# Rework of the hand-over from the expert-up and gate phase to the expert-down phase: SBUF overlay of the late buffers, opening of the PSUM accumulators, load order, and the schedule of the gate units

A Trainium2 kernel in raw Bass, reviewed for correctness before it was run.

## The reference

~~~python
import jax, jax.numpy as jnp
from jax import lax
import numpy as np
D_MODEL = 1024
BATCH = 1
SEQ = 512
DEPTH = 1
D_MIX = D_MODEL
D_ATTN = D_MIX // 2
N_ATTN_HEADS = 8
HEAD_DIM = D_ATTN // N_ATTN_HEADS
D_CONV = D_MIX - D_ATTN
CONV_WIDTH = 31
Q_BLOCK = 128
D_IN_PROJ = 3 * D_ATTN + N_ATTN_HEADS + 2 * D_CONV
N_KEYS = 128
N_EXPERTS = N_KEYS * N_KEYS
PEER_HEADS = 8
PEER_QUERY_DIM = 256
PEER_HALF = PEER_QUERY_DIM // 2
PEER_TOPK = 16
PEER_CHUNK = 128
D_PLE = 256
EPS = 1e-6
LN_EPS = 1e-5
kernel_name = "hymba_fox_conformer_peer_layer"
def rmsnorm(x, g, eps=EPS):
    xf = x.astype(jnp.float32)
    y = xf * lax.rsqrt(jnp.mean(xf * xf, axis=-1, keepdims=True) + eps)
    return (y * g.astype(jnp.float32)).astype(x.dtype)
def layernorm(x, g, b, eps=LN_EPS):
    xf = x.astype(jnp.float32)
    mu = jnp.mean(xf, axis=-1, keepdims=True)
    var = jnp.mean(jnp.square(xf - mu), axis=-1, keepdims=True)
    y = (xf - mu) * lax.rsqrt(var + eps)
    return (y * g.astype(jnp.float32) + b.astype(jnp.float32)).astype(x.dtype)
def forgetting_attention(q, k, v, logf):
    b, s, h, dh = q.shape
    scale = dh ** -0.5
    qh = q.transpose(0, 2, 1, 3)
    kh = k.transpose(0, 2, 1, 3)
    vh = v.transpose(0, 2, 1, 3)
    F = jnp.cumsum(logf.astype(jnp.float32), axis=1).transpose(0, 2, 1)
    outs = []
    for blk in range(s // Q_BLOCK):
        q0 = blk * Q_BLOCK
        end = q0 + Q_BLOCK
        qb = qh[:, :, q0:end]
        kb = kh[:, :, :end]
        vb = vh[:, :, :end]
        logits = jnp.einsum('bhqd,bhkd->bhqk', qb, kb).astype(jnp.float32) * scale
        logits = logits + F[:, :, q0:end, None] - F[:, :, None, :end]
        qpos = q0 + jnp.arange(Q_BLOCK)
        kpos = jnp.arange(end)
        mask = qpos[:, None] >= kpos[None, :]
        logits = jnp.where(mask[None, None], logits, jnp.finfo(jnp.float32).min)
        probs = jax.nn.softmax(logits, axis=-1)
        outs.append(jnp.einsum('bhqk,bhkd->bhqd', probs.astype(vb.dtype), vb))
    o = jnp.concatenate(outs, axis=2)
    return o.transpose(0, 2, 1, 3).reshape(b, s, h * dh)
def conformer_conv(a, g, conv_w, conv_b, ln_g, ln_b):
    u = a * jax.nn.sigmoid(g)
    y = lax.conv_general_dilated(
        u, conv_w.astype(u.dtype), window_strides=(1,), padding=[(CONV_WIDTH - 1, 0)],
        dimension_numbers=('NWC', 'WIO', 'NWC'), feature_group_count=D_CONV)
    y = y + conv_b.astype(y.dtype)
    y = layernorm(y, ln_g, ln_b)
    return jax.nn.silu(y)
def peer_ffn(xn, w_q, sub_keys1, sub_keys2, expert_u, expert_v):
    b, s, d = xn.shape
    qp = (xn @ w_q).reshape(b, s, PEER_HEADS, PEER_QUERY_DIM)
    q1, q2 = qp[..., :PEER_HALF], qp[..., PEER_HALF:]
    s1 = jnp.einsum('bshd,kd->bshk', q1, sub_keys1).astype(jnp.float32)
    s2 = jnp.einsum('bshd,kd->bshk', q2, sub_keys2).astype(jnp.float32)
    v1, i1 = lax.top_k(s1, PEER_TOPK)
    v2, i2 = lax.top_k(s2, PEER_TOPK)
    cand = (v1[..., :, None] + v2[..., None, :]).reshape(b, s, PEER_HEADS, PEER_TOPK * PEER_TOPK)
    vs, ic = lax.top_k(cand, PEER_TOPK)
    e1 = jnp.take_along_axis(i1, ic // PEER_TOPK, axis=-1)
    e2 = jnp.take_along_axis(i2, ic % PEER_TOPK, axis=-1)
    idx = e1 * N_KEYS + e2
    gates = jax.nn.softmax(vs, axis=-1)
    t = b * s
    n_sel = PEER_HEADS * PEER_TOPK
    xt = xn.reshape(t // PEER_CHUNK, PEER_CHUNK, d)
    it = idx.reshape(t // PEER_CHUNK, PEER_CHUNK, n_sel)
    gt = gates.reshape(t // PEER_CHUNK, PEER_CHUNK, n_sel).astype(xn.dtype)
    def chunk_fn(args):
        xc, ic_, gc = args
        act = jax.nn.gelu(jnp.einsum('ckd,cd->ck', expert_u[ic_], xc))
        return jnp.einsum('ck,ckd->cd', gc * act, expert_v[ic_])
    out = lax.map(chunk_fn, (xt, it, gt))
    return out.reshape(b, s, d)
def setup_inputs(seed: int = 0) -> dict:
    key = jax.random.key(seed)
    ks = jax.random.split(key, 24)
    f32 = jnp.float32
    nrm = lambda k, shape, sc: jax.random.normal(k, shape, f32) * sc
    gain = lambda k, shape: 1.0 + 0.05 * jax.random.normal(k, shape, f32)
    L = DEPTH
    return {
        "x": nrm(ks[0], (BATCH, SEQ, D_MODEL), 1.0),
        "p": nrm(ks[1], (DEPTH, BATCH, SEQ, D_PLE), 1.0),
        "ln_mix": gain(ks[2], (L, D_MODEL)),
        "w_in": nrm(ks[3], (L, D_MODEL, D_IN_PROJ), D_MODEL ** -0.5),
        "b_fgate": 2.0 + 0.5 * jax.random.normal(ks[4], (L, N_ATTN_HEADS), f32),
        "q_norm": gain(ks[5], (L, HEAD_DIM)),
        "k_norm": gain(ks[6], (L, HEAD_DIM)),
        "conv_w": nrm(ks[7], (L, CONV_WIDTH, 1, D_CONV), CONV_WIDTH ** -0.5),
        "conv_b": nrm(ks[8], (L, D_CONV), 0.02),
        "conv_ln_g": gain(ks[9], (L, D_CONV)),
        "conv_ln_b": nrm(ks[10], (L, D_CONV), 0.02),
        "attn_out_norm": gain(ks[11], (L, D_ATTN)),
        "conv_out_norm": gain(ks[12], (L, D_CONV)),
        "w_out": nrm(ks[13], (L, D_MIX, D_MODEL), D_MIX ** -0.5),
        "ln_ffn": gain(ks[14], (L, D_MODEL)),
        "w_peer_q": nrm(ks[15], (L, D_MODEL, PEER_HEADS * PEER_QUERY_DIM), D_MODEL ** -0.5),
        "sub_keys1": nrm(ks[16], (L, N_KEYS, PEER_HALF), PEER_HALF ** -0.5),
        "sub_keys2": nrm(ks[17], (L, N_KEYS, PEER_HALF), PEER_HALF ** -0.5),
        "expert_u": nrm(ks[18], (L, N_EXPERTS, D_MODEL), D_MODEL ** -0.5),
        "expert_v": nrm(ks[19], (L, N_EXPERTS, D_MODEL), PEER_HEADS ** -0.5),
        "ln_pl": gain(ks[20], (L, D_MODEL)),
        "w_pl_gate": nrm(ks[21], (L, D_MODEL, D_MODEL), D_MODEL ** -0.5),
        "w_pl_proj": nrm(ks[22], (L, D_PLE, D_MODEL), D_PLE ** -0.5),
    }
def reference(x, p, ln_mix, w_in, b_fgate, q_norm, k_norm, conv_w, conv_b, conv_ln_g, conv_ln_b,
              attn_out_norm, conv_out_norm, w_out, ln_ffn, w_peer_q, sub_keys1, sub_keys2,
              expert_u, expert_v, ln_pl, w_pl_gate, w_pl_proj):
    b, s, _ = x.shape
    h = x
    for i in range(DEPTH):
        xn = rmsnorm(h, ln_mix[i])
        z = xn @ w_in[i]
        o = 0
        q = z[..., o:o + D_ATTN]; o += D_ATTN
        k = z[..., o:o + D_ATTN]; o += D_ATTN
        v = z[..., o:o + D_ATTN]; o += D_ATTN
        f_logit = z[..., o:o + N_ATTN_HEADS]; o += N_ATTN_HEADS
        glu_a = z[..., o:o + D_CONV]; o += D_CONV
        glu_g = z[..., o:o + D_CONV]
        q = rmsnorm(q.reshape(b, s, N_ATTN_HEADS, HEAD_DIM), q_norm[i])
        k = rmsnorm(k.reshape(b, s, N_ATTN_HEADS, HEAD_DIM), k_norm[i])
        v = v.reshape(b, s, N_ATTN_HEADS, HEAD_DIM)
        logf = jax.nn.log_sigmoid(f_logit.astype(jnp.float32) + b_fgate[i].astype(jnp.float32))
        y_attn = forgetting_attention(q, k, v, logf)
        y_conv = conformer_conv(glu_a, glu_g, conv_w[i], conv_b[i], conv_ln_g[i], conv_ln_b[i])
        y = jnp.concatenate([rmsnorm(y_attn, attn_out_norm[i]),
                             rmsnorm(y_conv, conv_out_norm[i])], axis=-1)
        h = h + y @ w_out[i]
        h = h + peer_ffn(rmsnorm(h, ln_ffn[i]), w_peer_q[i], sub_keys1[i], sub_keys2[i],
                         expert_u[i], expert_v[i])
        gate = jax.nn.sigmoid(rmsnorm(h, ln_pl[i]) @ w_pl_gate[i])
        h = h + gate * (p[i] @ w_pl_proj[i])
    return h
_drawn_inputs = setup_inputs
def setup_inputs(seed=0):
    import zlib
    import numpy as np
    out = dict(_drawn_inputs(seed))
    spreads = {}
    factors = {'conv_ln_b': 3.472, 'ln_pl': 8.0}
    for name, (base, spread) in spreads.items():
        noise = np.random.default_rng([zlib.crc32(name.encode()), seed]).standard_normal(out[name].shape)
        drawn = base * np.exp(spread * noise) if base else spread * noise
        out[name] = __import__('jax').numpy.asarray(drawn.astype(out[name].dtype))
    for name, factor in factors.items():
        out[name] = (out[name] * factor).astype(out[name].dtype)
    return out
~~~

## The kernel before

This version passed the check below.

Parts that the change does not touch are left out, as marked.

~~~python
from contextlib import ExitStack
import concourse.bass as bass
from concourse import mybir
from concourse.alu_op_type import AluOpType as ALU
F32, F32R, BF16, U32 = mybir.dt.float32, mybir.dt.float32r, mybir.dt.bfloat16, mybir.dt.uint32
ACT = mybir.ActivationFunctionType
AX = mybir.AxisListType
P = 128
D = 1024
S = 512
TT = S // P
KC = D // P
DA = 512
CC = DA // P
H = 8
DH = DA // H
CW = 31
PH = 8
TOP = 16
NK = 128
PLE = 256
EPS, LN_EPS = 1e-6, 1e-5
NEG = -1e38
PROJ = 0
GLU = PROJ + PLE // P
FG = GLU + 2 * CC
QK = FG + 1
VV = QK + 2 * CC
WO = VV + CC
PQ = WO + KC
EU = PQ + 2 * PH
EV = EU + NK
GA = EV + NK
END = GA + KC
RING = 4
LEAD = 3
STEP = 16
CLEAD = 2
CHUNK = 32
GT = 4
GW = GT * CHUNK
UT = 4
UNITS = P // UT
UCHUNK = CHUNK // UT
URING = 4
C_LNMIX, C_LNFFN, C_LNPL, C_YG = 0, KC, 2 * KC, 3 * KC
C_QN = 4 * KC
C_KN = C_QN + 1
C_BF = C_KN + 1
C_CB = C_BF + 1
C_CW = C_CB + CC
C_END = C_CW + CC * CW
N_CONSTS = 26
def slot(s):
    return s % RING
def hybrid_layer(nc, x, pT, stream, cols, rows, keysT, out, act_dram, gate_dram):
    ctx = ExitStack()
    with ctx:
        def sb(name, shape, dt=F32):
            return ctx.enter_context(nc.sbuf_tensor(name, shape, dt))
        def sem(name):
            return ctx.enter_context(nc.semaphore(name))
# ... lines 63 to 81 left out
        ps = ctx.enter_context(nc.psum_tensor("ps", [P, 8, S], F32))
        front = ctx.enter_context(ExitStack())
        def fb(name, shape, dt=F32):
            return front.enter_context(nc.sbuf_tensor(name, shape, dt))
# ... lines 86 to 105 left out
        with ExitStack() as only_projection:
            def ob(name, shape, dt=F32):
                return only_projection.enter_context(nc.sbuf_tensor(name, shape, dt))
# ... lines 109 to 112 left out
        with ExitStack() as before_attention:
            def ob(name, shape, dt=F32):
                return before_attention.enter_context(nc.sbuf_tensor(name, shape, dt))
# ... lines 116 to 126 left out
        csg = fb("csg", [P, 2, DA])
        front.close()
        peer = ctx.enter_context(ExitStack())
        def eb(name, shape, dt=F32):
            return peer.enter_context(nc.sbuf_tensor(name, shape, dt))
        kT = eb("kT", [P, 2, NK])
        qp = eb("qp", [P, 2, S])
        hout = eb("hout", [P, RING, S])
        egb = eb("egb", [P, TT, 3, P])
        egs = eb("egs", [P, 3, P])
        egk = eb("egk", [P, 3, P])
        route = ctx.enter_context(ExitStack())
        def rb(name, shape, dt=F32):
            return route.enter_context(nc.sbuf_tensor(name, shape, dt))
# ... lines 141 to 145 left out
        i16f = rb("i16f", [P, PH, 2, TOP])
        cand = rb("cand", [P, PH // 2, TOP, TOP])
        cand2 = rb("cand2", [P, TOP * TOP])
        vs = rb("vs", [P, PH, TOP])
        ic = rb("ic", [P, PH, TOP], U32)
        ab = rb("ab", [P, 2, PH, TOP], U32)
        abf = rb("abf", [P, 2, PH, TOP])
        eq = rb("eq", [P, PH // 2, TOP, TOP])
        vd = rb("vd", [P, PH, TOP])
        vsum = rb("vsum", [P, PH])
        vrec = rb("vrec", [P, PH])
        route.close()
        gates = peer
        def rb(name, shape, dt=F32):
            return gates.enter_context(nc.sbuf_tensor(name, shape, dt))
        egT = rb("egT", [P, 3, P])
        key_t = rb("key_t", [P, 2, P], BF16)
        gate_t = rb("gate_t", [P, 3, P], BF16)
        gleft = rb("gleft", [P, P])
        iota4 = rb("iota4", [P, NK, UT], BF16)
        eq1 = rb("eq1", [P, 2, NK, UT], BF16)
        oh2 = rb("oh2", [P, URING, NK, UT], BF16)
        oh1 = rb("oh1", [P, URING, 3, NK, UT], BF16)
        gst = rb("gst", [P, 2, NK, CHUNK])
        peer.close()
        hq = sb("hq", [P, 2, GT, S])
        gq = sb("gq", [P, 2, S // CHUNK, GW])
        cf = sb("cf", [P, 2, S])
        chi = sb("chi", [P, 4, S], F32R)
        clo = sb("clo", [P, 4, S], F32R)
        zero = sb("zero", [P, S], BF16)
        sg = sb("sg", [P, 2, S])
        ov = sb("ov", [P, 4, S])
        p_in, col_in, row_in, key_in = (sem(n) for n in ("p_in", "col_in", "row_in", "key_in"))
        x_in = [sem(f"x_in{t}") for t in range(TT)]
        w_in = [sem(f"w_in{i}") for i in range(RING)]
        consts = sem("consts")
        qgain_done = sem("qgain_done")
        hi_done, lo_done = sem("hi_done"), sem("lo_done")
        mm_done = sem("mm_done")
        p_hi_done, p_lo_done = sem("p_hi_done"), sem("p_lo_done")
        pp_act, pp_dve = sem("pp_act"), sem("pp_dve")
        NORMS = ("x", "y", "h1", "h2")
        sq_done = {n: sem("sq_" + n) for n in NORMS}
        ms_done = {n: sem("ms_" + n) for n in NORMS}
# ... lines 191 to 209 left out
        h1_done, h2_done = sem("h1_done"), sem("h2_done")
        u_free = sem("u_free")
        qp_done, sc_mm, sc_done = sem("qp_done"), sem("sc_mm"), sem("sc_done")
        h_stored = [sem(f"h_stored{i}") for i in range(RING)]
        st_done, st_used, rt_a, vd_done, vexp_done, egb_done = (
            sem(n) for n in ("st_done", "st_used", "routing_steps", "vd_done", "vexp_done", "egb_done"))
        egs_done, eg_tr, egT_done, parts_done = (
            sem(n) for n in ("egs_done", "eg_tr", "egT_done", "parts_done"))
        iota4_done, eq1_done = sem("iota4_done"), sem("eq1_done")
        oh_done, g_mm, g_out = (sem(n) for n in ("oh_done", "g_mm", "g_out"))
        g_stored = [sem("g_stored0"), sem("g_stored1")]
        hq_in, gq_in = [sem("hq_in0"), sem("hq_in1")], [sem("gq_in0"), sem("gq_in1")]
        zero_done, acc_open = sem("zero_done"), sem("acc_open")
        cf_done, chi_done, clo_done = sem("cf_done"), sem("chi_done"), sem("clo_done")
        sg_done, sgp_pre, ov_done = sem("sg_done"), sem("sgp_pre"), sem("ov_done")
        out_done = [sem(f"out_done{i}") for i in range(4)]
        def wait(e, sm, value, g=None, per=STEP):
            e.wait_ge(sm, value if g is None else g * per + value)
        def turn(n, g, per=STEP):
            return n if g is None else g * per + n
        def split_hi(act, s, g=None):
            if s >= END:
                return
            wait(act, w_in[slot(s)], 16 * (s // RING + 1), g, 16 * STEP // RING)
            if s >= RING:
                wait(act, mm_done, s - RING + 1, g)
            act.activation(whi[:, slot(s)], raw[:, slot(s)], ACT.Copy).then_inc(hi_done, 1)
        def split_lo(dve, s, g=None):
            if s >= END:
                return
            wait(dve, hi_done, s + 1, g)
            dve.tensor_tensor(wlo[:, slot(s)], raw[:, slot(s)], whi[:, slot(s)], ALU.subtract).then_inc(lo_done, 1)
        def u_tile(pe, s, bank, g=None):
            wait(pe, lo_done, s + 1, g)
            wh = whi[:, slot(s)].rearrange("p (k c) -> p k c", k=KC)
            wl = wlo[:, slot(s)].rearrange("p (k c) -> p k c", k=KC)
            for k in range(KC):
                pe.matmul(ps[:, bank], wl[:, k], ahi[:, k], start=(k == 0), stop=False)
                pe.matmul(ps[:, bank], wh[:, k], alo[:, k], start=False, stop=False)
                last = pe.matmul(ps[:, bank], wh[:, k], ahi[:, k], start=False, stop=(k == KC - 1))
            last.then_inc(mm_done, 1)
        def v_tile(pe, s, a_hi, a_lo, first, final, g=None):
            wait(pe, lo_done, s + 1, g)
            for t in range(TT):
                tok = slice(t * P, (t + 1) * P)
                for n, (a, w) in enumerate(((a_lo, whi), (a_hi, wlo), (a_hi, whi))):
                    for half in range(2):
                        last = pe.matmul(ps[:, 2 * t + half], a[:, tok], w[:, slot(s), half * S:(half + 1) * S],
                                         start=(first and n == 0), stop=(final and n == 2))
            last.then_inc(mm_done, 1)
        def norm_src(name, t, g):
            if name == "y":
                return (att, yc)[g][:, t]
            return xs[:, t]
        def groups(name):
            return 2 if name == "y" else 1
        def width(name):
            return D // groups(name)
# ... lines 268 to 289 left out
        def norm_pe(pe, name, t):
            G = groups(name)
            for b in range(2):
                g = b if G == 2 else 0
                pe.wait_ge(diag_done[name], G * t + g + 1)
                for c in range(4):
                    col = c if G == 2 else 4 * b + c
                    last = pe.matmul(ps[:, 2 * t + b, c * P:(c + 1) * P],
                                     norm_src(name, t, g)[:, col * P:(col + 1) * P], diag[:, t, g],
                                     start=True, stop=True)
                last.then_inc(tr_done[name], 1)
        GAIN = {"x": C_LNMIX, "y": C_YG, "h1": C_LNFFN, "h2": C_LNPL}
# ... lines 302 to 313 left out
        def norm_act_hi(act, name, n):
            act.wait_ge(xf_done[name], n + 1)
            act.activation(norm_dst(ahi, n // 2, n % 2), xf[:, n % 2].rearrange("p (c t) -> p c t", c=4),
                           ACT.Copy).then_inc(nhi_done[name], 1)
        def norm_dve_lo(dve, name, n):
            dve.wait_ge(nhi_done[name], n + 1)
            dve.tensor_tensor(norm_dst(alo, n // 2, n % 2), xf[:, n % 2].rearrange("p (c t) -> p c t", c=4),
                              norm_dst(ahi, n // 2, n % 2), ALU.subtract).then_inc(nlo_done[name], 1)
        def norm_dve_split(dve, name):
            for n in range(2 * TT + 1):
                if n < 2 * TT:
                    norm_dve_gain(dve, name, n)
                if n >= 1:
                    norm_dve_lo(dve, name, n - 1)
        LN_AT = 20
        HEADS = [(q, h) for q in range(TT) for h in range(H)]
        def units(j):
            if not 4 <= j < STEP:
                return []
            first = [0, 2, 5, 8]
            i, turns = (j - 4) % 3, (j - 4) // 3
            return [8 * turns + u for u in range(first[i], first[i + 1])]
        block = ctx.enter_context(nc.Block())
        @block.sync
        def _(sp):
            def load(s, g=None):
                if s >= END:
                    return
                if s >= RING:
                    wait(sp, lo_done, s - RING + 1, g)
                sp.dma_start(raw[:, slot(s)], stream[turn(s, g)]).then_inc(w_in[slot(s)], 16)
            sp.dma_start(p_raw[:], pT).then_inc(p_in, 16)
            load(0)
            load(1)
            for t in range(TT):
                sp.dma_start(xs[:, t], x[t * P:(t + 1) * P, :]).then_inc(x_in[t], 16)
            sp.dma_start(colc[:], cols).then_inc(col_in, 16)
            sp.dma_start(lnrows[:], rows).then_inc(row_in, 16)
            for s in range(2, EU):
                load(s)
                if s == WO + 3:
                    sp.wait_ge(nlo_done["y"], 2 * TT)
                    sp.dma_start(kT[:], keysT).then_inc(key_in, 16)
            with sp.Fori(0, NK // STEP) as g:
                for j in range(STEP):
                    load(EU + j, g)
            def load_group(n, g=None):
                b = n % 2
                if g is None:
                    h_src, g_src = act_dram[GT * n:GT * n + GT], gate_dram[:, :, n * GW:(n + 1) * GW]
                else:
                    h_src = act_dram[bass.ds(g * STEP + GT * n, GT)]
                    g_src = gate_dram[:, :, bass.ds(g * (STEP * CHUNK) + n * GW, GW)]
                sp.dma_start(hq[:, b], h_src.rearrange("a p t -> p a t")).then_inc(hq_in[b], 16)
                sp.dma_start(gq[:, b], g_src.rearrange("c p n -> p c n")).then_inc(gq_in[b], 16)
            for s in range(EV, EV + RING):
                load(s)
            for i in range(RING):
                sp.wait_ge(h_stored[i], 16 * NK // RING)
            for b in range(2):
                sp.wait_ge(g_stored[b], 16 * S // CHUNK // 2)
            load_group(0)
            load_group(1)
            with sp.Fori(0, NK // STEP - 1) as g:
                for j in range(STEP):
                    load(EV + RING + j, g)
                    if j % GT == GT - 1:
                        wait(sp, cf_done, j + 1, g)
                        load_group(2 + j // GT, g)
            for s in range(EV + NK - STEP + RING, END):
                load(s)
                m = s - EV - RING
                if m % GT == GT - 1 and m // GT + 2 < NK // GT:
                    sp.wait_ge(cf_done, m + 1)
                    load_group(2 + m // GT)
            for n in range(2 * TT):
                t, half = n // 2, n % 2
                sp.wait_ge(ov_done, n + 1)
                sp.dma_start(out[t * P:(t + 1) * P, half * S:(half + 1) * S], ov[:, n % 4]).then_inc(out_done[n % 4], 16)
            for i in range(4):
                sp.wait_ge(out_done[i], 16 * 2 * TT // 4)
        @block.gpsimd
        def _(pool):
# ... lines 397 to 430 left out
            step(pool.iota(iota[:], pattern=[[1, P]], base=0, channel_multiplier=0,
                           allow_small_or_imprecise_dtypes=True))
            assert n[0] == N_CONSTS
        @block.scalar
        def _(act):
            def v_copy(n):
                act.wait_ge(v_tr, n + 1)
                act.activation(vt[:, :, n * P:(n + 1) * P], ps[:, 4 + n % 2].rearrange("p (t c) -> p t c", t=TT),
                               ACT.Copy).then_inc(vt_done, 1)
            act.wait_ge(p_in, 16)
            act.activation(p_hi[:], p_raw[:], ACT.Copy).then_inc(p_hi_done, 1)
            for s in range(2):
                split_hi(act, s)
# ... lines 444 to 453 left out
            for b in range(4):
                act.activation(pp[:, b // 2, (b % 2) * S:(b % 2 + 1) * S], ps[:, b], ACT.Copy).then_inc(pp_act, 1)
            for s in range(RING, GLU + LEAD):
                split_hi(act, s)
# ... lines 458 to 461 left out
            for s in range(GLU, WO):
# ... lines 463 to 480 left out
                elif s < VV:
# ... lines 482 to 485 left out
                    act.activation(sq[:, n % 2], ps[:, s % 2], ACT.Square).then_inc(sqk_done, 1)
                    act.activation(qk[:, n], ps[:, s % 2], ACT.Copy).then_inc(qkraw_done, 1)
                else:
                    n = s - VV
# ... lines 490 to 494 left out
                    if n >= 2:
                        act.wait_ge(v_tr, n - 1)
                    act.activation(vT[:, n % 2], ps[:, s % 2], ACT.Copy).then_inc(vT_done, 1)
                    if n >= 1:
                        v_copy(n - 1)
            v_copy(CC - 1)
            for i in range(len(HEADS) + 1):
# ... lines 502 to 518 left out
                if i >= 1:
# ... lines 520 to 524 left out
                    act.activation(pT_sb[:, (i - 1) % 2, :n], ps[:, 4 + (i - 1) % 2, :n],
                                   ACT.Copy).then_inc(pT_done, 1)
            for t in range(TT):
                act.wait_ge(att_done, 2 * t + 2)
# ... lines 529 to 548 left out
            for s in range(PQ, EU + 1):
                n = s - PQ
                if s < EU:
                    split_hi(act, s + LEAD)
                    act.wait_ge(mm_done, s + 1)
                    if n >= 2:
                        act.wait_ge(sc_mm, n - 1)
                    act.activation(qp[:, n % 2], ps[:, s % 2], ACT.Copy).then_inc(u_free, 1)
                if n >= 1:
                    act.wait_ge(sc_mm, n)
                    act.activation(sc[:, :, (n - 1) * NK:n * NK],
                                   ps[:, 2 + (n - 1) % 2].rearrange("p (t k) -> p t k", t=TT),
                                   ACT.Copy).then_inc(sc_done, 1)
            def gelu(n, g=None):
                wait(act, mm_done, EU + n + 1, g)
                if n >= RING:
                    wait(act, h_stored[n % RING], 16 * (n // RING), g, 16 * STEP // RING)
                act.activation(hout[:, n % RING], ps[:, (EU + n) % 2], ACT.Gelu_apprx_tanh).then_inc(u_free, 1)
                wait(act, u_free, 2 * PH + n + 1, g)
                act.dma_start(act_dram[turn(n, g)], hout[:, n % RING]).then_inc(h_stored[n % RING], 16)
            def routing_turn(it, g=None):
                if it >= 1:
                    wait(act, st_used, it, g, 1)
                act.activation(st[:], sc[:, turn(it, g, 1)].rearrange("p (h k) -> p h k", k=NK),
                               ACT.Copy).then_inc(st_done, 1)
                for j in range(STEP):
                    split_hi(act, EU + it * STEP + j + LEAD, g)
                    gelu(it * STEP + j, g)
                wait(act, vd_done, it + 1, g, 1)
                act.activation(vd[:], vd[:], ACT.Exp).then_inc(vexp_done, 1)
            act.wait_ge(sc_done, 2 * PH)
            routing_turn(0)
            with act.Fori(0, TT - 1) as g:
                routing_turn(1, g)
            def gate_turn(it, g=None):
                wait(act, egb_done, TT)
                if it >= 1:
                    wait(act, eg_tr, it, g, 1)
                act.activation(egs[:], egb[:, turn(it, g, 1)], ACT.Copy).then_inc(egs_done, 1)
                for j in range(STEP):
                    split_hi(act, EU + (TT + it) * STEP + j + LEAD, g)
                    gelu((TT + it) * STEP + j, g)
                    if j == 1:
                        wait(act, eg_tr, it + 1, g, 1)
                        if it >= 1:
                            wait(act, parts_done, 6 * it, g, 6)
                        act.activation(egT[:], ps[:, 6, 0:3 * P].rearrange("p (n t) -> p n t", n=3),
                                       ACT.Copy).then_inc(egT_done, 1)
                    for u in units(j):
                        k = UNITS * it + u
                        buf = (u // UCHUNK) % 2
                        wait(act, g_mm, k + 1, g, UNITS)
                        if u % UCHUNK == 0 and k >= 2 * UCHUNK:
                            wait(act, g_stored[buf], 16 * (k // UCHUNK // 2), g, 16 * P // CHUNK // 2)
                        tok = (u % UCHUNK) * UT
                        act.activation(gst[:, buf, :, tok:tok + UT].rearrange("p e t -> p t e"),
                                       ps[:, 2 + u % 4].rearrange("p (t e) -> p t e", t=UT),
                                       ACT.Copy).then_inc(g_out, 1)
                        if u % UCHUNK == UCHUNK - 1:
                            wait(act, g_out, k + 1, g, UNITS)
                            act.dma_start(gate_dram[turn(k // UCHUNK, g, P // CHUNK)],
                                          gst[:, buf].rearrange("p e t -> p (e t)")).then_inc(g_stored[buf], 16)
            gate_turn(0)
            with act.Fori(0, TT - 1) as g:
                gate_turn(1, g)
            def coef_hi(m, g=None):
# ... lines 615 to 617 left out
                if m >= 4:
                    wait(act, mm_done, EV + m - 3, g)
                act.activation(chi[:, m % 4], cf[:, m % 2], ACT.Copy).then_inc(chi_done, 1)
            def expert_v_turn(it, g=None):
                for j in range(STEP):
                    split_hi(act, EV + it * STEP + j + LEAD, g)
                    coef_hi(it * STEP + j + CLEAD, g)
            for b in range(2):
# ... lines 626 to 644 left out
            for n in range(2 * TT):
                if n >= 2:
                    act.wait_ge(ov_done, n - 1)
                act.activation(sg[:, n % 2], ps[:, n], ACT.Sigmoid).then_inc(sg_done, 1)
        @block.vector
        def _(dve):
# ... lines 651 to 762 left out
            for i in range(len(HEADS) + 2):
                if i < len(HEADS):
# ... lines 765 to 767 left out
                    dve.tensor_reduce(nmax[:, i:i + 1], ps[:, 2 + i % 2, :n], AX.X, ALU.max,
                                      negate=True).then_inc(max_done, 1)
                if i >= 2 and (i - 2) % 4 == 3:
                    heads_out((i - 2) // H, (i - 2) // 4 % 2)
# ... lines 772 to 799 left out
            def routing_turn(it, g=None):
# ... lines 801 to 845 left out
                if it >= 1:
                    wait(dve, egb_done, it, g, 1)
                for j in range(STEP):
                    split_lo(dve, EU + it * STEP + j + LEAD, g)
                    if j < PH:
                        last = top16(lambda r: v16[:, j, r], lambda r: i16[:, j, r], lambda r: st[:, 2 * j + r],
                                     [st2[:, 0], st2[:, 1]])
                        if j == PH - 1:
                            need(last)
                            dve.tensor_copy(i16f[:], i16[:]).then_inc(st_used, 1)
                    else:
                        h = j - PH
                        if h == 0:
# ... lines 859 to 878 left out
                dve.sem_clear(rt_a)
                dve.tensor_copy(egb[:, turn(it, g, 1)], egk[:]).then_inc(egb_done, 1)
            routing_turn(0)
            with dve.Fori(0, TT - 1) as g:
                routing_turn(1, g)
            dve.wait_ge(egb_done, TT)
            dve.tensor_copy(iota4[:], iota[:].unsqueeze(2).broadcast_to([P, NK, UT])).then_inc(iota4_done, 1)
            dve.wait_ge(iota4_done, 1)
            def key_and_gate_parts(it, g):
# ... lines 888 to 891 left out
                if it >= 1:
                    wait(dve, oh_done, UNITS * it, g, UNITS)
                dve.tensor_copy(key_t[:], egT[:, 0:2]).then_inc(parts_done, 1)
                step(2, dve.tensor_copy(gate_t[:, 0], egT[:, 2]))
# ... lines 896 to 899 left out
            def one_hot_rows(u, it, g):
                k = UNITS * it + u
                tok = slice(UT * u, UT * (u + 1))
                shape = [P, NK, UT]
                if k >= 2:
                    wait(dve, oh_done, k - 1, g, UNITS)
                dve.tensor_tensor(eq1[:, k % 2], iota4[:], key_t[:, 0, tok].unsqueeze(1).broadcast_to(shape),
                                  ALU.is_equal).then_inc(eq1_done, 1)
                if k >= URING:
                    wait(dve, g_mm, k - URING + 1, g, UNITS)
                dve.tensor_tensor(oh2[:, u % URING], iota4[:], key_t[:, 1, tok].unsqueeze(1).broadcast_to(shape),
                                  ALU.is_equal)
                wait(dve, eq1_done, k + 1, g, UNITS)
                dve.tensor_tensor(oh1[:, u % URING], eq1[:, k % 2].unsqueeze(1).broadcast_to([P, 3, NK, UT]),
                                  gate_t[:, :, tok].unsqueeze(2).broadcast_to([P, 3, NK, UT]),
                                  ALU.mult).then_inc(oh_done, 1)
            def gate_turn(it, g=None):
                for j in range(STEP):
                    split_lo(dve, EU + (TT + it) * STEP + j + LEAD, g)
                    if j == 2:
                        key_and_gate_parts(it, g)
                    for u in units(j + 1):
                        one_hot_rows(u, it, g)
            gate_turn(0)
            with dve.Fori(0, TT - 1) as g:
                gate_turn(1, g)
            def coef(m):
                b, e = (m // GT) % 2, m % GT
                return (hq[:, b, e].rearrange("p (c t) -> p c t", c=S // CHUNK),
                        gq[:, b, :, e * CHUNK:(e + 1) * CHUNK])
            def coef_make(m, g=None):
                if m >= NK:
                    return
                if m % GT == 0:
                    b, turns = (m // GT) % 2, STEP // GT // 2
                    wait(dve, hq_in[b], 16 * (m // GT // 2 + 1), g, 16 * turns)
                    wait(dve, gq_in[b], 16 * (m // GT // 2 + 1), g, 16 * turns)
                if m >= 2:
                    wait(dve, clo_done, m - 1, g)
                a, w = coef(m)
                dve.tensor_tensor(cf[:, m % 2].rearrange("p (c t) -> p c t", c=S // CHUNK), a, w,
                                  ALU.mult).then_inc(cf_done, 1)
            def coef_lo(m, g=None):
                if m >= NK:
                    return
                wait(dve, chi_done, m + 1, g)
                dve.tensor_tensor(clo[:, m % 4], cf[:, m % 2], chi[:, m % 4], ALU.subtract).then_inc(clo_done, 1)
            def expert_v_turn(it, g=None):
                for j in range(STEP):
                    split_lo(dve, EV + it * STEP + j + LEAD, g)
                    coef_make(it * STEP + j + CLEAD, g)
                    coef_lo(it * STEP + j + CLEAD, g)
            for b in range(2):
                dve.wait_ge(g_stored[b], 16 * S // CHUNK // 2)
            dve.memset(zero[:], 0.0).then_inc(zero_done, 1)
            for m in range(CLEAD):
                coef_make(m)
                coef_lo(m)
            expert_v_turn(0)
            with dve.Fori(0, NK // STEP - 2) as g:
                expert_v_turn(1, g)
            expert_v_turn(NK // STEP - 1)
            dve.wait_ge(mm_done, GA)
            for t in range(TT):
                dve.tensor_tensor(xs[:, t].rearrange("p (b n) -> p b n", b=2), ps[:, 2 * t:2 * t + 2],
                                  xs[:, t].rearrange("p (b n) -> p b n", b=2), ALU.add).then_inc(h2_done, 1)
            for t in range(TT):
# ... lines 967 to 972 left out
            for n in range(2 * TT):
                t, half = n // 2, n % 2
                part = slice(half * S, (half + 1) * S)
                dve.wait_ge(sg_done, n + 1)
                dve.tensor_tensor(sg[:, n % 2], sg[:, n % 2], pp[:, t, part], ALU.mult).then_inc(sgp_pre, 1)
                dve.wait_ge(sgp_pre, n + 1)
                if n >= 4:
                    dve.wait_ge(out_done[n % 4], 16 * (n // 4))
                dve.tensor_tensor(ov[:, n % 4], sg[:, n % 2], xs[:, t, part], ALU.add).then_inc(ov_done, 1)
        @block.tensor
        def _(pe):
            pe.wait_ge(p_lo_done, 1)
            for s in range(PROJ, GLU):
                v_tile(pe, s, p_hi[:, s - PROJ], p_lo[:, s - PROJ], s == PROJ, s == GLU - 1)
            pe.wait_ge(pp_act, 4)
            pe.wait_ge(pp_dve, 4)
# ... lines 989 to 995 left out
            def qk_spread(n):
# ... lines 997 to 999 left out
                if n >= 2:
                    pe.wait_ge(qk_done, n - 1)
                pe.matmul(ps[:, 2 + n % 2], selq[:, n], r3[:], start=True, stop=True).then_inc(qk_rms, 1)
            def v_transpose(n):
                pe.wait_ge(vT_done, n + 1)
# ... lines 1005 to 1009 left out
            def bank_wait(s):
# ... lines 1011 to 1013 left out
                if p < FG:
                    c = (p - GLU) // 2
                    pe.wait_ge(glu_done if (p - GLU) % 2 else sig_done, c + 1)
                elif p == FG:
                    pe.wait_ge(f_act, 1)
                elif p < VV:
                    pe.wait_ge(qkraw_done, p - QK + 1)
                else:
                    pe.wait_ge(vT_done, p - VV + 1)
            for s in range(GLU, WO):
# ... lines 1024 to 1035 left out
            def att_logits(i):
# ... lines 1037 to 1043 left out
                pe.matmul(bank[:, :n], self_[:, h], f3[:, :n], start=False, stop=False)
                pe.matmul(bank[:, n - P:n], identb[:], negmask[:], start=False, stop=True).then_inc(logits, 1)
            def att_transpose(i):
                q, h = HEADS[i]
# ... lines 1048 to 1053 left out
            def att_values(i):
                q, h = HEADS[i]
                pe.wait_ge(pT_done, i + 1)
                if q >= 1 and h % 4 == 0:
                    pe.wait_ge(att_done, 2 * q - 1 + h // 4)
                for k in range(q + 1):
# ... lines 1060 to 1085 left out
            for s in range(WO, PQ):
                v_tile(pe, s, ahi[:, s - WO], alo[:, s - WO], s == WO, s == PQ - 1)
            for t in range(TT):
                norm_pe(pe, "h1", t)
            pe.wait_ge(nlo_done["h1"], 2 * TT)
            pe.wait_ge(key_in, 16)
            for s in range(PQ, EU + 1):
                n = s - PQ
                if s < EU:
                    if n >= 2:
                        pe.wait_ge(u_free, n - 1)
                    u_tile(pe, s, s % 2)
                if n >= 1:
                    m = n - 1
                    pe.wait_ge(u_free, m + 1)
                    if m >= 2:
                        pe.wait_ge(sc_done, m - 1)
                    for t in range(TT):
                        last = pe.matmul(ps[:, 2 + m % 2, t * NK:(t + 1) * NK], qp[:, m % 2, t * P:(t + 1) * P],
                                         kT[:, m % 2], start=True, stop=True)
                    last.then_inc(sc_mm, 1)
            def expert_u(n, g=None):
                wait(pe, u_free, 2 * PH + n - 1, g)
                u_tile(pe, EU + n, (EU + n) % 2, g)
            with pe.Fori(0, TT) as g:
                for j in range(STEP):
                    expert_u(j, g)
            def gate_turn(it, g=None):
                for j in range(STEP):
                    expert_u((TT + it) * STEP + j, g)
                    if j == 0:
                        wait(pe, egs_done, it + 1, g, 1)
                        if it >= 1:
                            wait(pe, egT_done, it, g, 1)
                        for i in range(3):
                            last = pe.transpose(ps[:, 6, i * P:(i + 1) * P], egs[:, i], ident[:])
                        last.then_inc(eg_tr, 1)
                    for u in units(j):
                        k = UNITS * it + u
                        wait(pe, oh_done, k + 1, g, UNITS)
                        if k >= 4:
                            wait(pe, g_out, k - 3, g, UNITS)
                        for t in range(UT):
                            for part in range(3):
                                last = pe.matmul(ps[:, 2 + u % 4, t * NK:(t + 1) * NK], oh2[:, u % URING, :, t],
                                                 oh1[:, u % URING, part, :, t], start=(part == 0), stop=(part == 2))
                        last.then_inc(g_mm, 1)
            gate_turn(0)
            with pe.Fori(0, TT - 1) as g:
                gate_turn(1, g)
            pe.wait_ge(zero_done, 1)
            pe.wait_ge(u_free, 2 * PH + NK)
            pe.wait_ge(g_out, UNITS * TT)
            for b in range(8):
                pe.matmul(ps[:, b], zero[:, 0:P], zero[:], start=True, stop=False)
            def expert_v_turn(it, g=None):
                for j in range(STEP):
                    m = it * STEP + j
                    wait(pe, clo_done, m + 1, g)
                    v_tile(pe, EV + m, chi[:, m % 4], clo[:, m % 4], False, m == NK - 1, g)
            expert_v_turn(0)
            with pe.Fori(0, NK // STEP - 2) as g:
                expert_v_turn(1, g)
            expert_v_turn(NK // STEP - 1)
            for t in range(TT):
                if t == 0:
                    pe.wait_ge(h2_done, TT)
                norm_pe(pe, "h2", t)
            pe.wait_ge(nlo_done["h2"], 2 * TT)
            for s in range(GA, END):
                v_tile(pe, s, ahi[:, s - GA], alo[:, s - GA], s == GA, s == END - 1)
def kernel(**inputs):
    import numpy as np
# ... lines 1159 to 1161 left out
    depth, batch = a["ln_mix"].shape[0], a["x"].shape[0]
    assert depth == 1 and batch == 1 and a["x"].shape[1:] == (S, D)
    def k_major(w):
        return w.reshape(KC, P, P).transpose(1, 0, 2).reshape(P, D)
# ... lines 1166 to 1178 left out
    for m in range(2 * PH):
        stream[PQ + m] = k_major(a["w_peer_q"][0][:, m * P:(m + 1) * P])
    stream[EU:EV] = a["expert_u"][0].reshape(NK, NK, KC, P).transpose(0, 3, 2, 1).reshape(NK, P, D)
    stream[EV:GA] = a["expert_v"][0].reshape(NK, NK, D)
    stream[GA:END] = a["w_pl_gate"][0].reshape(KC, P, D)
    cols = np.zeros((P, C_END), np.float32)
# ... lines 1185 to 1202 left out
    arrays = {k: np.ascontiguousarray(v) for k, v in arrays.items()}
    nc = bacc.Bacc("TRN2", target_bir_lowering=False, num_devices=1)
    aps = [nc.dram_tensor(k, v.shape, F32, kind="ExternalInput").ap() for k, v in arrays.items()]
    out = nc.dram_tensor("layer_out", (S, D), F32, kind="ExternalOutput").ap()
    act_dram = nc.dram_tensor("act_dram", (NK, P, S), F32, kind="Internal").ap()
    gate_dram = nc.dram_tensor("gate_dram", (S // CHUNK, P, NK * CHUNK), F32, kind="Internal").ap()
# ... lines 1209 to 1212 left out
~~~

## The change

The change shortens the passage from the last gate and expert-up work to the expert-down accumulation. The coefficient inputs are placed over the one-hot and staging buffers, so that `hout` and `qp` stay live and the first two groups can be fetched while the last activations are still being stored. The zero matmuls that opened the eight accumulators give way to `start` on the first expert-down tile, which visits banks 0 and 1 last. The gate units run four per step in steps 4 to 11, with the transposes one step later, so the gate data is complete before the last expert-up tiles.

~~~diff
--- before.py
+++ after.py
@@ -154,9 +154,9 @@
         vd = rb("vd", [P, PH, TOP])
         vsum = rb("vsum", [P, PH])
         vrec = rb("vrec", [P, PH])
         route.close()
-        gates = peer
+        gates = ctx.enter_context(ExitStack())
         def rb(name, shape, dt=F32):
             return gates.enter_context(nc.sbuf_tensor(name, shape, dt))
         egT = rb("egT", [P, 3, P])
         key_t = rb("key_t", [P, 2, P], BF16)
@@ -166,17 +166,18 @@
         eq1 = rb("eq1", [P, 2, NK, UT], BF16)
         oh2 = rb("oh2", [P, URING, NK, UT], BF16)
         oh1 = rb("oh1", [P, URING, 3, NK, UT], BF16)
         gst = rb("gst", [P, 2, NK, CHUNK])
-        peer.close()
+        gates.close()
         hq = sb("hq", [P, 2, GT, S])
+        before_gst = 3 * P * 4 + 5 * P * 2 + P * 4 + (3 + 4 * URING) * NK * UT * 2
+        sb("gap", [P, (before_gst - 2 * GT * S * 4) // 4])
         gq = sb("gq", [P, 2, S // CHUNK, GW])
-        cf = sb("cf", [P, 2, S])
         chi = sb("chi", [P, 4, S], F32R)
         clo = sb("clo", [P, 4, S], F32R)
-        zero = sb("zero", [P, S], BF16)
-        sg = sb("sg", [P, 2, S])
-        ov = sb("ov", [P, 4, S])
+        cf = qp
+        sg = cf
+        ov = hout
         p_in, col_in, row_in, key_in = (sem(n) for n in ("p_in", "col_in", "row_in", "key_in"))
         x_in = [sem(f"x_in{t}") for t in range(TT)]
         w_in = [sem(f"w_in{i}") for i in range(RING)]
         consts = sem("consts")
@@ -218,9 +219,8 @@
         iota4_done, eq1_done = sem("iota4_done"), sem("eq1_done")
         oh_done, g_mm, g_out = (sem(n) for n in ("oh_done", "g_mm", "g_out"))
         g_stored = [sem("g_stored0"), sem("g_stored1")]
         hq_in, gq_in = [sem("hq_in0"), sem("hq_in1")], [sem("gq_in0"), sem("gq_in1")]
-        zero_done, acc_open = sem("zero_done"), sem("acc_open")
         cf_done, chi_done, clo_done = sem("cf_done"), sem("chi_done"), sem("clo_done")
         sg_done, sgp_pre, ov_done = sem("sg_done"), sem("sgp_pre"), sem("ov_done")
         out_done = [sem(f"out_done{i}") for i in range(4)]
         def wait(e, sm, value, g=None, per=STEP):
@@ -249,9 +249,11 @@
                 last = pe.matmul(ps[:, bank], wh[:, k], ahi[:, k], start=False, stop=(k == KC - 1))
             last.then_inc(mm_done, 1)
         def v_tile(pe, s, a_hi, a_lo, first, final, g=None):
             wait(pe, lo_done, s + 1, g)
-            for t in range(TT):
+            for t in ((1, 2, 3, 0) if s == EV and first else range(TT)):
+                if s == EV and first and t == 0:
+                    pe.wait_ge(u_free, 2 * PH + NK)
                 tok = slice(t * P, (t + 1) * P)
                 for n, (a, w) in enumerate(((a_lo, whi), (a_hi, wlo), (a_hi, whi))):
                     for half in range(2):
                         last = pe.matmul(ps[:, 2 * t + half], a[:, tok], w[:, slot(s), half * S:(half + 1) * S],
@@ -327,13 +329,9 @@
                     norm_dve_lo(dve, name, n - 1)
         LN_AT = 20
         HEADS = [(q, h) for q in range(TT) for h in range(H)]
         def units(j):
-            if not 4 <= j < STEP:
-                return []
-            first = [0, 2, 5, 8]
-            i, turns = (j - 4) % 3, (j - 4) // 3
-            return [8 * turns + u for u in range(first[i], first[i + 1])]
+            return [(j - 4) * 4 + i for i in range(4)] if 4 <= j < 4 + UNITS // 4 else []
         block = ctx.enter_context(nc.Block())
         @block.sync
         def _(sp):
             def load(s, g=None):
@@ -365,16 +363,20 @@
                     h_src = act_dram[bass.ds(g * STEP + GT * n, GT)]
                     g_src = gate_dram[:, :, bass.ds(g * (STEP * CHUNK) + n * GW, GW)]
                 sp.dma_start(hq[:, b], h_src.rearrange("a p t -> p a t")).then_inc(hq_in[b], 16)
                 sp.dma_start(gq[:, b], g_src.rearrange("c p n -> p c n")).then_inc(gq_in[b], 16)
-            for s in range(EV, EV + RING):
+            for s in range(EV, EV + RING - 1):
                 load(s)
             for i in range(RING):
-                sp.wait_ge(h_stored[i], 16 * NK // RING)
+                sp.wait_ge(h_stored[i], 16 * 2 * GT // RING)
             for b in range(2):
                 sp.wait_ge(g_stored[b], 16 * S // CHUNK // 2)
+            sp.wait_ge(g_mm, UNITS * TT)
             load_group(0)
             load_group(1)
+            load(EV + RING - 1)
+            for i in range(RING):
+                sp.wait_ge(h_stored[i], 16 * NK // RING)
             with sp.Fori(0, NK // STEP - 1) as g:
                 for j in range(STEP):
                     load(EV + RING + j, g)
                     if j % GT == GT - 1:
@@ -580,16 +582,17 @@
             routing_turn(0)
             with act.Fori(0, TT - 1) as g:
                 routing_turn(1, g)
             def gate_turn(it, g=None):
-                wait(act, egb_done, TT)
-                if it >= 1:
-                    wait(act, eg_tr, it, g, 1)
-                act.activation(egs[:], egb[:, turn(it, g, 1)], ACT.Copy).then_inc(egs_done, 1)
                 for j in range(STEP):
+                    if j == 1:
+                        wait(act, egb_done, TT)
+                        if it >= 1:
+                            wait(act, eg_tr, it, g, 1)
+                        act.activation(egs[:], egb[:, turn(it, g, 1)], ACT.Copy).then_inc(egs_done, 1)
                     split_hi(act, EU + (TT + it) * STEP + j + LEAD, g)
                     gelu((TT + it) * STEP + j, g)
-                    if j == 1:
+                    if j == 2:
                         wait(act, eg_tr, it + 1, g, 1)
                         if it >= 1:
                             wait(act, parts_done, 6 * it, g, 6)
                         act.activation(egT[:], ps[:, 6, 0:3 * P].rearrange("p (n t) -> p n t", n=3),
@@ -915,9 +918,9 @@
                                   ALU.mult).then_inc(oh_done, 1)
             def gate_turn(it, g=None):
                 for j in range(STEP):
                     split_lo(dve, EU + (TT + it) * STEP + j + LEAD, g)
-                    if j == 2:
+                    if j == 3:
                         key_and_gate_parts(it, g)
                     for u in units(j + 1):
                         one_hot_rows(u, it, g)
             gate_turn(0)
@@ -950,9 +953,8 @@
                     coef_make(it * STEP + j + CLEAD, g)
                     coef_lo(it * STEP + j + CLEAD, g)
             for b in range(2):
                 dve.wait_ge(g_stored[b], 16 * S // CHUNK // 2)
-            dve.memset(zero[:], 0.0).then_inc(zero_done, 1)
             for m in range(CLEAD):
                 coef_make(m)
                 coef_lo(m)
             expert_v_turn(0)
@@ -1112,9 +1114,9 @@
                     expert_u(j, g)
             def gate_turn(it, g=None):
                 for j in range(STEP):
                     expert_u((TT + it) * STEP + j, g)
-                    if j == 0:
+                    if j == 1:
                         wait(pe, egs_done, it + 1, g, 1)
                         if it >= 1:
                             wait(pe, egT_done, it, g, 1)
                         for i in range(3):
@@ -1132,18 +1134,14 @@
                         last.then_inc(g_mm, 1)
             gate_turn(0)
             with pe.Fori(0, TT - 1) as g:
                 gate_turn(1, g)
-            pe.wait_ge(zero_done, 1)
-            pe.wait_ge(u_free, 2 * PH + NK)
             pe.wait_ge(g_out, UNITS * TT)
-            for b in range(8):
-                pe.matmul(ps[:, b], zero[:, 0:P], zero[:], start=True, stop=False)
             def expert_v_turn(it, g=None):
                 for j in range(STEP):
                     m = it * STEP + j
                     wait(pe, clo_done, m + 1, g)
-                    v_tile(pe, EV + m, chi[:, m % 4], clo[:, m % 4], False, m == NK - 1, g)
+                    v_tile(pe, EV + m, chi[:, m % 4], clo[:, m % 4], m == 0, m == NK - 1, g)
             expert_v_turn(0)
             with pe.Fori(0, NK // STEP - 2) as g:
                 expert_v_turn(1, g)
             expert_v_turn(NK // STEP - 1)
~~~

## The check

The check is the build for the chip, then a run in the instruction-level simulator with its race detector on. The run must end, and the outputs must be finite and agree with the reference within bounds. The ways it can end:

A. it passes
B. a data race: two accesses to the same memory (SBUF, PSUM or DRAM) that nothing orders, a PSUM bank conflict among them
C. a semaphore race: a wait that different increments can meet, or an increment or clear that is not ordered with a wait and can change what the wait sees
D. deadlock or hang: instructions wait on each other for ever, whether the build finds the cycle, the simulator stops, or the run times out
E. NaN or inf turns up in an output or on the way
F. wrong values: finite, but they differ from the reference by more than the check allows
G. a read of memory that was never written or still holds another tile's data, or an access out of bounds
H. the build refuses the kernel: no space, an operand or instruction that the hardware rules do not allow, or a check of the builder such as low-precision accumulation
I. the chip stops the program with an error

## The review, before the run

**SBUF overlay.** This carries the most risk.
- The `gates` sizes per partition are `egT` 1536, `key_t` and `gate_t` 1280, `gleft` 512, `iota4` 1024, `eq1` 2048, `oh2` 4096 and `oh1` 12288. They sum to 22784, which equals `before_gst`.
- `hq` takes 16384 and `gap` takes 6400, so `gq` starts exactly where `gst` did. `gq`, `chi` and `clo` (16384 + 8192 + 8192) fill `gst`'s 32768 bytes.
- The top stays at 22528 + 55552 = 78080 bytes above the `peer` base, the top of the old `gates` buffers. Closing is last in, first out.

**`hq` over the one-hot buffers.** The fetch follows `sp.wait_ge(g_mm, UNITS * TT)`, which is 128, the final count.
- The matmuls that increment `g_mm` waited for `oh_done`. That follows the DVE reads of `iota4`, `eq1`, `key_t` and `gate_t`, and, through `parts_done`, those of `egT` and `gleft`.
- Nothing under `hq` is in use after that.

**`gq`, `chi` and `clo` over `gst`.** SP waits for 16·16/2 = 128 on each `g_stored`. Each buffer has two stores per turn over four turns, also 128. `chi` is written after `cf_done`, which follows `hq_in` and `gq_in`, so it is behind the same wait.

**Early read of `act_dram`.** `16 * 2 * GT // RING` is 32, two stores per slot, which covers tiles 0 to 7. `load_group(0)` and `load_group(1)` read only those.
- The third store on a slot is issued only after ACT has waited for 32, so no other increment can meet this wait.
- Stores to other tiles may be in flight, at disjoint addresses. The old kernel already kept four such dynamic stores in flight.
- Groups 2 and later come after the full wait of 512.

**Aliases.**
- `cf = qp`: the score matmuls that read `qp` end before routing begins, and the shape and dtype match.
- `sg = cf`: the last `coef_lo` leads through `clo_done` and `mm_done` to the final sigmoids.
- `ov = hout`: SP waits for all `h_stored` before the later loads, whose `w_in` and `hq_in` reach DVE. Both shapes are `[P, 4, S]`.

**PSUM.** For tile `EV`, each bank gets `start` on its first matmul only (n = 0), over 128 partitions and 512 columns. As the Trainium skill's "PSUM — Partial Sum Buffer" says, that clears the bank's written bits and overwrites, so the zero matmuls are not needed.
- Banks 2 to 5 are freed by `g_out` 128.
- Bank 6 was read before `egT_done`, which reaches PE through DVE and `oh_done`.
- Banks 0 and 1 are visited last, after `u_free` = 16 + 128 = 144.
- `m == 0` is true only in turn 0, and `mm_done` still follows the tile's last matmul.

**Unit schedule.** `units(j)` gives 32 units in steps 4 to 11, each once.
- DVE in step j makes the rows for step j+1 and needs `g_mm` of step j, because `URING` is 4.
- PE in step j needs rows from DVE step j−1 and `g_out` of step j−1. ACT in step j needs PE step j. No edge goes backwards.
- The shifted chain is ACT copy at 1, PE transpose at 1, ACT copy at 2, DVE parts at 3, first units at 4. `egs`, bank 6 and `egT` keep their reuse waits.
- ACT's step 0 now precedes the `egb_done` wait. It needs tile `EU+64` split, and DVE does that during routing.

**Load order.** The last gate step needs `split_hi(EV + 2)`, and `EV` to `EV + 2` are loaded before SP blocks.
- The `g_mm` and `g_stored` waits depend on steps up to 11, which need no later tile.
- `load(EV + RING - 1)` needs `lo_done` = `EV`, reached at DVE step 12. It is first used in expert-down step 0. No cycle results, and slot order is unchanged.

**Leftovers.** `zero_done` and `acc_open` have no visible user left. Numerics are the same: adding onto zero becomes an overwrite.

The place to trust least is the early `load_group(0)`, since it reuses the one-hot space and reads `act_dram` while stores go on. The counts above close it.

A 89%, B 4%, C 1%, D 2%, E 0.5%, F 1%, G 1%, H 1%, I 0.5%.

Forecast: A

## The result

The version passed the check.

## Which parts matter

Each of these was run through the same check:

- the change without its part at lines 331 to 377 (from `if not 4 <= j < STEP:`) of the kernel before: passed the check
- the change without its part at lines 584 to 919 (from `wait(act, egb_done, TT)`) of the kernel before: passed the check

## Why

The version passed, and both runs with a part left out passed too. The orderings below come from reading the code. The two runs show which parts the pass does not depend on.

**New buffers over the one-hot and staging space.** `hq`, `gap`, `gq`, `chi` and `clo` fill the space that `gates.close()` frees.
- SP starts `load_group(0)` only after `sp.wait_ge(g_stored[b], 16 * S // CHUNK // 2)`, which is 128 on each buffer and the final count.
- ACT issues a gate store only after it has waited for `g_mm` and then `g_out` of that unit. The last stores therefore already imply every read of `oh2` and `oh1`.
- `sp.wait_ge(g_mm, UNITS * TT)` states the same order again. The run without the part at lines 331 to 377 lacks that wait, keeps the overlay, and passed.
- Loading before the `g_stored` wait could write `gq` over `gst` while stores still read it (not run).

**Stores of `hout` and early reads of `act_dram`.** The first `h_stored` wait is 32, two stores per slot, so tiles 0 to 7 have landed; groups 0 and 1 read only those.
- Before reusing a slot, ACT waits for that slot's earlier stores, so no later increment can meet the wait early.
- The second wait, `16 * NK // RING` = 512, comes before the `Fori`. Nothing else in the printed code waits for the last store on each slot.
- Dropping it would leave tiles 124 to 127 unordered against the last group's fetch, and `hout` unordered against the writes to `ov` (not run).

**Opening the accumulators.** `m == 0` is true only in `expert_v_turn(0)`; in the `Fori` `m` is 16 to 31, and in the last turn 112 to 127.
- `start=(first and n == 0)` marks only the first of three products per bank, so the other two add.
- Banks 2 to 5 are free after `pe.wait_ge(g_out, UNITS * TT)`. Banks 0 and 1 come last, after `pe.wait_ge(u_free, 2 * PH + NK)`, which is 16 + 128 = 144.
- PE's earlier `wait(pe, clo_done, m + 1, g)` already implies that count. `clo_done` follows `chi_done`, and ACT makes `chi` after the gate turns, where it has itself waited for `u_free` 144 before the store of the last GELU. The `u_free` wait in `v_tile` states the order again.

**Aliases.** `cf = qp` follows the score matmuls through `sc_done` and the routing. `sg = cf` follows `clo_done` and the later tiles. All shapes and dtypes agree.

**Unit schedule and load order.** `units` covers 0 to 31 once, in steps 4 to 11.
- ACT's last gate step splits `EV + 2`, and `EV` to `EV + 2` are loaded before SP blocks.
- `load(EV + RING - 1)` needs `lo_done` = `EV`, reached at DVE step 12. SP's earlier waits need nothing past the units of step 11.
- With only two tiles loaded early and the old units running to step 15, ACT would stop at that split while SP waited for the last gate stores: a deadlock (not run).

**Shifted egs, egT and parts steps.** The run without lines 584 to 919 puts ACT's copies and DVE's parts back one step, keeps PE's transposes at step 1, and passed. The semaphores carry this order; the step numbers do not.

**Not settled.** The overlay, the aliases and the opening by `start` were present in every run of the change, so none was tested alone. Whether `gap` is needed is not shown: without it the buffers would still fit and would still be written after the same waits. No timing is shown.

## On a chip

Nothing shown ran on a chip, so the pass leaves open any effect there that the simulator does not model. The opening by `start` agrees with the Trainium skill's "PSUM — Partial Sum Buffer", which reports for trn2 that a first matmul clears the written bits of the bank over the quadrants it writes. The same page says that two engines in one bank and quadrant at the same time raise an error, so the order before the writes to banks 0 to 5 matters there as well.

## The review in hindsight

The forecast was right. What decided it was counting each hand-over with real numbers: 22784 bytes on both sides of the overlay, 128 on each `g_stored`, 32 and then 512 on `h_stored`, and the load of `EV + 2` ahead of SP's waits. The count of 144 on `u_free` is right too, but PE's `clo_done` wait already implies it.

One attribution was narrower than the code. For `hq` over the one-hot buffers the review rested on "The fetch follows `sp.wait_ge(g_mm, UNITS * TT)`". The `g_stored` waits already order that space, because ACT's last gate stores come after its waits for `g_mm` and `g_out`. The run without lines 331 to 377 has no such SP wait and passed.

Likewise the least-trusted place, the early `load_group(0)`, was covered twice. Before its last gate stores ACT has itself waited for far more than 32 on every `h_stored`. The second `h_stored` wait, which in the printed code is the only one for the last four stores, deserved more of the attention; the review does name it, under `ov = hout` and for groups 2 and later.

## What to carry to other kernels

When buffers are laid over ones that another phase still uses, name for each byte range the last access and the final semaphore count that proves it is done, and check which other waits already imply the same order. A wait that looks like the guard may be redundant: here ACT's last gate stores already imply the `g_mm` count, and the version without the `g_mm` wait on SP also passed. When zeroing matmuls give way to a start flag, check that the flag falls on the first matmul into each bank and on no later one, and that the bank's earlier readers are waited for; the Trainium skill's "PSUM — Partial Sum Buffer" explains why that flag overwrites the old contents.
